# Encoder layer: recurrent and convolution mixer, then top-4 mixture of experts

A Trainium2 kernel in Tile, and a series of changes to it. Each change is traced through the code, then its result is given.

The kernel runs one encoder layer on 256 tokens of width 1024. `steps` holds the projections, branch products and output products; `run` splits each weight chunk into a high and a low part two steps ahead, multiplies them with `mm3`, and advances generators such as `factors` and `head` between products. Weight chunks pass through pools of `ck` tiles, and `load_ahead` starts expert weights, nearly all of them in the slots that the mixer's `hold` and `hold_c` tiles leave. Thirty-two experts are then processed in pairs, PSUM banks come from tags "a" (3 slots) and "b" (5 slots), and a `tc.If` block handles tokens beyond an expert's capacity. The framework derives the semaphores from the recorded reads and writes of each tile, and `tc.manual_schedule` keeps the listed engines in the written order.

## The inputs

The reference program's inputs, by name, type and shape:

~~~text
x: float32 [1, 256, 1024]
w_in: float32 [1, 1024, 6144]
conv_w: float32 [1, 3, 512]
p_a: float32 [1, 512, 1024]
hgrn_lb_logits: float32 [2, 2, 512]
hgrn_norm_w: float32 [1, 512]
p_b: float32 [1, 512, 1024]
w_o: float32 [1, 1024, 1024]
ln1_g: float32 [1, 1024]
ln1_b: float32 [1, 1024]
w_router: float32 [1, 1024, 32]
b_router: float32 [1, 32]
w1: float32 [1, 32, 1024, 2048]
b1: float32 [1, 32, 2048]
w2: float32 [1, 32, 1024, 1024]
b2: float32 [1, 32, 1024]
ln2_g: float32 [1, 1024]
ln2_b: float32 [1, 1024]
~~~

## The kernel

This version passes the check below. Parts that the changes do not touch are left out, as marked.

~~~python
from contextlib import ExitStack
import concourse.bass as bass
import concourse.tile as tile
from concourse import mybir
from concourse._compat import with_exitstack
from concourse.bass import ds
from concourse.masks import make_identity
F32 = mybir.dt.float32
BF16 = mybir.dt.bfloat16
I32 = mybir.dt.int32
U32 = mybir.dt.uint32
F32R = mybir.dt.float32r
AF = mybir.ActivationFunctionType
OP = mybir.AluOpType
AX = mybir.AxisListType
P = 128
T = 256
NT = T // P
DM = 1024
NK = DM // P
NH = 4
CH = 32
NCH = T // CH
NE = 32
TOPK = 4
DFF = 1024
CAP = 64
OFF = 1024.0
NA, NB, NC_, ND = 4, 9, 4, 4
DN_ALPHA = 2.0 ** 0.25
LIMIT = 7.0
SW_ALPHA = 1.702
LN_EPS = 1e-5
RMS_EPS = 1e-6
@with_exitstack
def encoder(ctx: ExitStack, tc: tile.TileContext, x, w_in, conv_w, p_a, lbl, norm_w, p_b, w_o, ln1_g, ln1_b,
# ... lines 37 to 44 left out
    const = ctx.enter_context(tc.tile_pool(name="const", bufs=1))
    psum = ctx.enter_context(tc.tile_pool(name="psum", bufs=4, space=bass.MemoryType.PSUM))
    chunks_a = ctx.enter_context(tc.tile_pool(name="chunks_a", bufs=NA, side="right"))
    mix_ctx = ExitStack()
    m1 = mix_ctx.enter_context(tc.tile_pool(name="operands", bufs=1))
    sp = mix_ctx.enter_context(tc.tile_pool(name="split", bufs=3))
    m2_ctx = ExitStack()
    mp = m2_ctx.enter_context(tc.tile_pool(name="mixer", bufs=1))
    rt = ctx.enter_context(tc.tile_pool(name="routing", bufs=1, side="right"))
    chunks_b = ctx.enter_context(tc.tile_pool(name="chunks_b", bufs=NB, side="right"))
    chunks_c = ctx.enter_context(tc.tile_pool(name="chunks_c", bufs=NC_, side="right"))
    def bank(tag, name):
        return psum.tile([P, 512], F32, name=name, tag=tag, bufs={"a": 3, "b": 5}[tag])
    def rows_chunk(src, k, pool=chunks_a, cuts=1):
        ck = pool.tile([P, 2048], F32, name="ck")
        if k == 1:
            nc.sync.dma_start(ck, src)
            return ck
        v, src = ck.rearrange("p (k f) -> p k f", k=k), src.rearrange("(k p) f -> p k f", p=P)
        for i in range(cuts):
            ks = slice(i * k // cuts, (i + 1) * k // cuts)
            nc.sync.dma_start(v[:, ks], src[:, ks])
        return v
    xs = const.tile([P, NT, DM], F32, name="xs")
    nc.sync.dma_start(xs[:, 0, :], x[0:P, :])
    nc.sync.dma_start(xs[:, 1, :], x[P:T, :])
    xh = m1.tile([P, NK, T], F32R, name="xh", tag="xh")
    xl = m1.tile([P, NK, T], F32R, name="xl", tag="xl")
    yah = m1.tile([P, 4, T], F32R, name="yah", tag="yah")
    yal = m1.tile([P, 4, T], F32R, name="yal", tag="yal")
    ybh = m1.tile([P, 4, T], F32R, name="ybh", tag="ybh")
    ybl = m1.tile([P, 4, T], F32R, name="ybl", tag="ybl")
    NR = 64
    rows = mp.tile([NR, P], F32, name="rows")
    def load_rows():
        nc.sync.dma_start(rows[0:16, :], lbl.rearrange("a l (h d) -> (a l h) d", d=P))
        nc.sync.dma_start(rows[16:28, :], conv_w.rearrange("k (j d) -> (k j) d", d=P))
        nc.sync.dma_start(rows[28:32, :], norm_w.rearrange("a (h d) -> (a h) d", d=P))
        nc.sync.dma_start(rows[32:40, :], ln1_g.rearrange("a (k d) -> (a k) d", d=P))
        nc.sync.dma_start(rows[40:48, :], ln1_b.rearrange("a (k d) -> (a k) d", d=P))
        nc.sync.dma_start(rows[48:56, :], ln2_g.rearrange("a (k d) -> (a k) d", d=P))
        nc.sync.dma_start(rows[56:64, :], ln2_b.rearrange("a (k d) -> (a k) d", d=P))
    ident = const.tile([P, P], F32, name="ident")
    make_identity(nc, ident)
    mhalf = const.tile([P, 2], F32, name="mhalf")
    nc.vector.memset(mhalf, -0.5)
    seg = mp.tile([P, 2 * T], F32, name="seg")
    nc.vector.memset(seg, 1.0)
    nc.vector.memset(seg.rearrange("p (c t) -> p c t", t=CH)[:, :, 0:1], 0.0)
    smask_f = mp.tile([P, 2, NT, CH], F32, name="smask_f")
# ... lines 95 to 101 left out
    smask = mp.tile([P, 2, NT, CH], U32, name="smask")
    nc.vector.tensor_copy(smask, smask_f)
    tri = const.tile([P, P], BF16, name="tri")
# ... lines 105 to 109 left out
    ones_sq = const.tile([P, P], BF16, name="ones_sq")
    nc.vector.memset(ones_sq, 1.0)
    iota_e = const.tile([P, NE], F32, name="iota_e")
    nc.gpsimd.iota(iota_e, pattern=[[1, NE]], base=0, channel_multiplier=0, allow_small_or_imprecise_dtypes=True)
    iota_s = const.tile([P, CAP], F32, name="iota_s")
    nc.gpsimd.iota(iota_s, pattern=[[1, CAP]], base=-int(OFF), channel_multiplier=0,
                   allow_small_or_imprecise_dtypes=True)
    ones_row = const.tile([1, P], F32, name="ones_row")
    nc.vector.memset(ones_row, 1.0)
    stack = const.tile([P, NE], F32, name="stack")
# ... lines 120 to 122 left out
    sel = const.tile([96, NE], BF16, name="sel")
    nc.vector.tensor_copy(sel, stack[0:96, :])
    cols = const.tile([P, NR], F32, name="cols")
# ... lines 126 to 129 left out
    lb = mp.tile([P, 2, NH], F32, name="lb")
    oml = mp.tile([P, 2, NH], F32, name="oml")
    noml = mp.tile([P, 2, NH], F32, name="noml")
    def constants():
        cp = bank("b", "cp")
        nc.tensor.transpose(cp[:, 0:NR], rows, ident[0:NR, 0:NR])
        yield
        nc.vector.tensor_copy(cols, cp[:, 0:NR])
        lmax = mp.tile([P, 2, NH], F32, name="lmax")
        nc.vector.tensor_max(lmax, lg4[:, :, 0], lg4[:, :, 1])
        lex = mp.tile([P, 2, 2, NH], F32, name="lex")
        for l in range(2):
            nc.vector.tensor_sub(lex[:, :, l], lg4[:, :, l], lmax)
        nc.scalar.activation(lex, lex, AF.Exp)
        yield
        lsum = mp.tile([P, 2, NH], F32, name="lsum")
        nc.vector.tensor_add(lsum, lex[:, :, 0], lex[:, :, 1])
        nc.vector.reciprocal(lsum, lsum)
        nc.vector.tensor_mul(lb, lex[:, :, 0], lsum)
        nc.vector.tensor_scalar(oml, lb, -1.0, 1.0, op0=OP.mult, op1=OP.add)
        nc.vector.tensor_scalar(noml, oml, -1.0, None, op0=OP.mult)
        yield
    def mm3(dst, pairs, start, stop):
        todo = [(st[a], mv[b]) for a, b in ((0, 0), (0, 1), (1, 0)) for st, mv in pairs]
        for i, (st, mv) in enumerate(todo):
            mm(dst, st, mv, start=start and i == 0, stop=stop and i == len(todo) - 1, skip_group_check=True)
    def two_parts(hi, lo, src):
        nc.scalar.copy(hi, src)
        nc.vector.tensor_tensor(lo, src, hi, op=OP.subtract)
    assert (NB, NC_) == (9, 4)
    hold_c = [chunks_c.tile([P, 2048], F32, name="ck") for _ in range(NC_)]
# ... lines 161 to 166 left out
    hold = [chunks_b.tile([P, 2048], F32, name="ck") for _ in range(NB)]
    half_of = lambda n, i: hold[n][:, i * 1024:(i + 1) * 1024]
    dirs = lambda n, i: half_of(n, i).rearrange("p (d h t) -> p d h t", d=2, h=2)
    xx0, sig1, omf, qt, lf, sig0 = [dirs(*n) for n in ((2, 0), (2, 1), (3, 0), (4, 0), (4, 1), (7, 0))]
    kt = lf
    sig, xxs = [sig0, sig1], [xx0, sig0]
    dec = half_of(3, 1).rearrange("p (d t) -> p d t", d=2)
    kns = half_of(7, 1).rearrange("p (i d n e) -> p i d n e", i=2, d=2, n=NT)
    Ss = [hold[5 + i].rearrange("p (d c e) -> p d c e", d=2, c=NCH) for i in range(2)]
    gs = mp.tile([P, 2, 2, NCH], F32, name="gs")
    gr = mp.tile([P, 2, 2, NCH], F32, name="gr")
    vs = rt.tile([P, 2, NT, 2, P], F32, name="v", tag="xg")
    cfs = rt.tile([P, 2, 2, NT, CH], F32, name="cf", tag="oneh", bufs=2)
    ybs = [rt.tile([P, NT, P], F32, name="yb", tag=t, bufs=n) for t, n in (("oneh", 2), ("oh", 1))]
    nc.gpsimd.memset(dgs, 0.0)
    nc.gpsimd.memset(gs, 0.0)
    mxh = mxl = None
    op_, held = [], []
    steps, loads, loaded = [], [], []
    later, tasks, parts, last_use = [], [], {}, {}
    def add_load(load):
        loads.append(load)
        return len(loads) - 1
    def add_step(ck, view, shape, products, after=None, tiles=None):
        last_use[ck] = len(steps)
        steps.append((ck, view, shape, products, after, tiles))
    def load_on(n):
        while len(loaded) < len(loads) and (len(loaded) < NA or last_use[len(loaded) - NA] < n):
            loaded.append(loads[len(loaded)]())
    def split(n):
        ck, view, shape, _, _, tiles = steps[n]
        src = view(loaded[ck])
        if tiles:
            hi, lo = tiles()
        else:
            hi = sp.tile([P] + shape, F32R, name="hi")
            lo = sp.tile([P] + shape, F32R, name="lo")
        nc.scalar.copy(hi, src)
        nc.vector.tensor_tensor(lo, src, hi, op=OP.subtract)
        parts[n] = (hi, lo)
    ahead, PF = [], [8, 10, 26, 29, 34, 37, 39, 40, 42, 43, 47, 53, 58, 58]
    pools = {"a": chunks_a, "b": chunks_b, "c": chunks_c}
    ring = "b" * NB + "c" * NC_ + "a" * NA + "d" * ND
    turn = [0]
    def slot():
        turn[0] += 1
        return pools[ring[(turn[0] - 1) % len(ring)]]
    def load_w1_part(e, k):
        return rows_chunk(w1[e, k * P:(k + 1) * P, :], 1, slot())
    def load_w2_part(e, q):
        return rows_chunk(w2[e, 2 * q * P:(2 * q + 2) * P, :], 2, slot())
    def load_ahead():
        e, j = divmod(len(ahead), NK + 4)
        ahead.append(load_w1_part(e, j) if j < NK else load_w2_part(e, j - NK))
    def run(first, last):
        for n in range(first, last):
            if n + 2 < len(steps):
                split(n + 2)
                load_on(n + 3)
            todo, later[:] = later[:], []
            for f in todo:
                f()
            if len(ahead) < len(PF) and n >= PF[len(ahead)]:
                load_ahead()
            _, _, _, products, after, _ = steps[n]
            w = parts.pop(n)
            for i in range(2):
                products(w, i)
                if i and after:
                    later.append(after)
                for t in list(tasks):
                    if n + i / 2 >= t[0] and (2 * n + i) % t[2] == 0 and next(t[1], "end") == "end":
                        tasks.remove(t)
    def project(c0, after, natural=False):
        state = {}
        def half(h):
            def products(w, i):
                if h == 0 and i == 0:
                    state["ps"] = bank("a", "pj").rearrange("p (i f) -> p i f", i=2)
                pv = state["ps"]
                s = slice(i * P, (i + 1) * P)
                if natural:
                    pairs = [((xh[:, k, s], xl[:, k, s]), (w[0][:, k - 4 * h, :], w[1][:, k - 4 * h, :]))
                             for k in range(4 * h, 4 * h + 4)]
                else:
                    pairs = [((w[0][:, k - 4 * h, s], w[1][:, k - 4 * h, s]), (xh[:, k, :], xl[:, k, :]))
                             for k in range(4 * h, 4 * h + 4)]
                mm3(pv[:, i, :], pairs, h == 0 and i == 0, h == 1)
            return products
        ck = add_load(lambda: rows_chunk(w_in[:, c0:c0 + H2], NK, cuts=2 if c0 == 1536 else 1))
        for h in range(2):
            add_step(ck, lambda ck, h=h: ck[:, h * 4:h * 4 + 4, :], [4, H2], half(h),
                     (lambda: after(state["ps"])) if h else None)
    def got_q(p):
        def f(ps):
            hs = slice(2 * p, 2 * p + 2)
            nc.scalar.activation(qT[:, hs, :], ps, AF.Sigmoid)
            later.append(lambda: nc.vector.tensor_mul(qT[:, hs, :], qT[:, hs, :], ps))
        return f
    def got_f(p, d):
        def f(ps):
            nc.scalar.activation(sig[p][:, d], ps, AF.Sigmoid)
        return f
    def got_i(p):
        def f(ps):
            nc.scalar.copy(vs[:, p], ps.rearrange("p n (h e) -> p n h e", h=2))
        return f
    def factors(p):
        s = sig[p]
        for d in range(2):
            for h2 in range(2):
                h = 2 * p + h2
                nc.scalar.activation(lf[:, d, h2], s[:, d, h2], AF.Ln, bias=lb[:, d, h:h + 1],
                                     scale=oml[:, d, h:h + 1])
        yield
        yield
        lff = lf.rearrange("p d h t -> p d (h t)")
        nc.vector.tensor_tensor_scan(dec[:, 0, :], seg, lff[:, 0, :], 0.0, op0=OP.mult, op1=OP.add)
        yield
        nc.vector.tensor_tensor_scan(dec[:, 1, ::-1], seg, lff[:, 1, ::-1], 0.0, op0=OP.mult, op1=OP.add)
        for d in range(2):
            for h2 in range(2):
                h = 2 * p + h2
                nc.scalar.activation(omf[:, d, h2], s[:, d, h2], AF.Identity, bias=oml[:, d, h:h + 1],
                                     scale=noml[:, d, h:h + 1])
        yield
        yield
        p0, nchk = dec.ap[0], 2 * NCH
        b4 = dec.rearrange("p d (c t) -> p d c t", t=CH)
        bref = bass.AP(tensor=dec.tensor, offset=dec.offset + CH // 2 - 1, ap=[p0, [2 * T + 1, 2], [CH, nchk], [0, CH]])
        flat = lambda z: z.rearrange("p d h t -> p (d h t)")
        four = lambda z: z.rearrange("p d h (c t) -> p d (h c) t", t=CH)
        xx = xxs[p]
        nc.vector.tensor_tensor(four(xx), b4, bref, op=OP.subtract)
        at = lambda i: [dec[:, d].rearrange("p (h c t) -> p h c t", h=2, t=CH)[:, :, :, i if d == 0 else CH - 1 - i]
                        for d in range(2)]
        mid, end = at(CH // 2 - 1), at(CH - 1)
        for d in range(2):
            nc.vector.tensor_tensor(gr[:, d], end[d], mid[d], op=OP.subtract)
            now, was = (slice(1, NCH), slice(0, NCH - 1)) if d == 0 else (slice(0, NCH - 1), slice(1, NCH))
            nc.vector.tensor_tensor(gs[:, d, :, now], mid[d][:, :, now], gr[:, d, :, was], op=OP.add)
        yield
        yield
        qb = qT[:, None, 2 * p:2 * p + 2, :].to_broadcast([P, 2, 2, T])
        nc.scalar.activation(gs, gs, AF.Exp)
        nc.scalar.activation(flat(qt), flat(xx), AF.Exp)
        yield
        nc.scalar.activation(flat(kt), flat(xx), AF.Exp, scale=-1.0)
        yield
        nc.vector.tensor_mul(qt, qt, qb)
        yield
        nc.vector.tensor_mul(kt, kt, omf)
        yield
        yield
        nc.vector.tensor_tensor(four(xx), four(qt), gs.rearrange("p d h c -> p d (h c)")[:, :, :, None]
                                .to_broadcast([P, 2, 2 * NCH, CH]), op=OP.mult)
        yield
    def head(h):
# ... lines 325 to 377 left out
        ss = mp.tile([P, NT], F32, name="ss", bufs=2)
# ... lines 379 to 382 left out
        rs = mp.tile([P, NT], F32, name="rs", bufs=2)
# ... lines 384 to 395 left out
        two_parts(ybh[:, h, :], ybl[:, h, :], yt)
    def got_c(p):
        def f(ps):
            nc.scalar.copy(cc, ps)
            nc.gpsimd.memset(z[:, :, 0:1], 0.0)
            nc.gpsimd.memset(z[:, :, T + 1:T + 2], 0.0)
        return f
    def got_h(p):
        def f(ps):
            nc.vector.tensor_mul(z[:, :, 1:T + 1], cc, ps)
            def conv():
                for i in range(2):
                    j = 2 * p + i
                    nc.scalar.activation(cc[:, i], z[:, i, 0:T], AF.Copy, scale=taps[:, 0, j:j + 1])
                    for n in (1, 2):
                        nc.vector.scalar_tensor_tensor(cc[:, i], z[:, i, n:n + T], taps[:, n, j:j + 1], cc[:, i],
                                                       op0=OP.mult, op1=OP.add)
            later.append(conv)
        return f
    def got_b(p):
        def f(ps):
            nc.vector.tensor_mul(cc, cc, ps)
            later.append(lambda: two_parts(yah[:, 2 * p:2 * p + 2, :], yal[:, 2 * p:2 * p + 2, :], cc))
        return f
    def got_g(p):
        def f(ps):
            hs = slice(2 * p, 2 * p + 2)
            nc.scalar.activation(gwT[:, hs, :], ps, AF.Sigmoid)
            def silu():
                for i in range(2):
                    h = 2 * p + i
                    nc.vector.scalar_tensor_tensor(gwT[:, h, :], gwT[:, h, :], nw[:, h:h + 1], ps[:, i, :],
                                                   op0=OP.mult, op1=OP.mult)
            later.append(silu)
        return f
    def got_gate(q, i):
        return lambda ps: nc.scalar.activation(sg[q][:, i], ps, AF.Sigmoid)
    wr = const.tile([P, NK, NE], F32, name="wr")
    br_col = mp.tile([NE, 1], F32, name="br_col")
    bsp = const.tile([96, 2 * DM], BF16, name="bsp")
    rrow = const.tile([P, 2, NE], F32, name="rrow")
    def load_small():
        nc.sync.dma_start(wr, w_r.rearrange("(k p) e -> p k e", p=P))
        nc.sync.dma_start(br_col, b_r.rearrange("a e -> e a"))
        yield
    def biases():
        def load(src):
            bf = half_of(8, len(bfs) % 2)[0:96]
            for r in range(3):
                nc.sync.dma_start(bf[r * NE:(r + 1) * NE, :], src)
            return bf
        bfs = []
        for i in range(2):
            bfs.append(load(b1[:, i * DM:(i + 1) * DM]))
        yield
        for i in range(2):
            bf, dst = bfs[i], bsp[:, i * DM:(i + 1) * DM]
            nc.scalar.copy(dst, bf)
            yield
            for n in (2 * NE, NE):
                nc.vector.tensor_tensor(bf[0:n], bf[0:n], dst[0:n], op=OP.subtract)
                yield
                nc.scalar.copy(dst[0:n], bf[0:n])
            yield
    def router_constants():
        gb = cols[:, 32:48].rearrange("p (i k) -> p k i", i=2)
        pe_ = bank("b", "pe_")
        for k in range(NK):
            g = slice(k % 4 * NE, (k % 4 + 1) * NE)
            mm(pe_[g, 0:2], wr[:, k, :], gb[:, k, :], start=k < 4, stop=k >= 4)
        yield
        nc.vector.tensor_tensor(wr, wr, g1c[:, :, None].to_broadcast([P, NK, NE]), op=OP.mult)
        rcol = mp.tile([P, 2], F32, name="rcol")
        nc.vector.tensor_copy(rcol, pe_[:, 0:2])
        nc.vector.tensor_add(rcol[0:NE, 1:2], rcol[0:NE, 1:2], br_col)
        yield
        pr_ = bank("b", "pr_")
        for i in range(2):
            mm(pr_[:, i * NE:(i + 1) * NE], rcol[:, 1 - i:2 - i].to_broadcast([P, P]), stack, start=True, stop=True)
        yield
        nc.vector.tensor_copy(rrow, pr_[:, 0:2 * NE].rearrange("p (i e) -> p i e", i=2))
        yield
    def branch(q, i):
        w, yh, yl = ((p_a, yah, yal), (p_b, ybh, ybl))[i]
        state = {}
        if q % 2 == 0:
            branch_ck[i] = add_load(lambda: rows_chunk(w[:, q // 2 * 512:(q // 2 + 1) * 512], 4))
        def products(wp, jj):
            if jj == 0:
                state["ps"] = bank("a", "ab").rearrange("p (i t) -> p i t", i=2)
            s = slice(jj * P, (jj + 1) * P)
            mm3(state["ps"][:, jj, :], [((wp[0][:, k, s], wp[1][:, k, s]), (yh[:, k, :], yl[:, k, :]))
                                        for k in range(4)], jj == 0, True)
        def after():
            nc.vector.tensor_mul(sg[q][:, i], sg[q][:, i], state["ps"])
            if i:
                nc.vector.tensor_tensor(sg[q][:, 0], sg[q][:, 0], sg[q][:, 1], op=OP.add)
                two_parts(mxh[:, 2 * q:2 * q + 2, :], mxl[:, 2 * q:2 * q + 2, :], sg[q][:, 0])
        add_step(branch_ck[i], lambda ck: ck[:, :, (q % 2) * H2:(q % 2 + 1) * H2], [4, H2], products, after)
    branch_ck = {}
    def out_step(k):
        if k % 2 == 0:
            branch_ck["o"] = add_load(lambda: rows_chunk(w_o[k * P:(k + 2) * P, :], 2))
        def products(w, tt):
            if k >= 4:
                if tt:
                    held.append((k, w))
                return
            if k == 0 and tt == 0:
                op_.extend([bank("b", f"op{n}{i}") for i in range(2)] for n in range(NT))
            for i in range(2):
                c, s = slice(i * 512, (i + 1) * 512), slice(tt * P, (tt + 1) * P)
                mm3(op_[tt][i], [((mxh[:, k, s], mxl[:, k, s]), (w[0][:, c], w[1][:, c]))], k == 0, False)
        tiles = None
        if k >= 6:
            tags = ("yah", "yal") if k == 6 else ("ybh", "ybl")
            tiles = lambda: [m1.tile([P, 1024], F32R, name=f"wo{k}{i}", tag=t) for i, t in enumerate(tags)]
        add_step(branch_ck["o"], lambda ck: ck[:, k % 2, :], [1024], products, None, tiles)
    gate = lambda q, i: project(4096 + i * DM + q * H2, got_gate(q, i))
    for p in range(2):
        project(1536 + p * H2, got_q(p))
        for d in range(2):
            project(2048 + d * 512 + p * H2, got_f(p, d))
        project(3072 + p * H2, got_i(p), natural=True)
        project(3584 + p * H2, got_g(p))
    for q in range(3):
        for i in range(2):
            gate(q, i)
    for p in range(2):
        project(512 + p * H2, got_c(p))
        project(1024 + p * H2, got_h(p))
        project(p * H2, got_b(p))
    for i in range(2):
        gate(3, i)
    n_in = len(steps)
    for q in range(4):
        for i in range(2):
            branch(q, i)
    n_br = len(steps)
    for k in range(NK):
        out_step(k)
    tasks += [[0.5, constants(), 1], [3, load_small(), 2], [7, factors(0), 1], [14, head(0), 1],
              [16.5, head(1), 1], [20.5, factors(1), 1], [28, head(2), 1], [30.5, head(3), 1], [28, biases(), 3],
              [44, router_constants(), 2]]
    ENG = {mybir.EngineType.SP, mybir.EngineType.PE, mybir.EngineType.Activation, mybir.EngineType.DVE,
           mybir.EngineType.Pool}
    with tc.manual_schedule(engines=ENG):
        loaded.append(loads[0]())
        load_rows()
        load_on(0)
        tps = [bank("ab"[kk % 2], "tp").rearrange("p (k t) -> p k t", k=2) for kk in range(NK // 2)]
        for tt in range(NT):
            for k in range(NK):
                nc.tensor.transpose(tps[k // 2][:, k % 2, tt * P:(tt + 1) * P], xs[:, tt, k * P:(k + 1) * P], ident)
        for kk in range(NK // 2):
            two_parts(xh[:, 2 * kk:2 * kk + 2, :], xl[:, 2 * kk:2 * kk + 2, :], tps[kk])
            if kk == 1:
                split(0)
        split(1)
        run(0, n_in)
        mxh = m1.tile([P, NK, T], F32R, name="mxh", tag="xh")
        mxl = m1.tile([P, NK, T], F32R, name="mxl", tag="xl")
        run(n_in, n_br + 4)
        assert not tasks
    m2_ctx.close()
    run(n_br + 4, n_br + NK)
    def wo_part(tt, i, part):
        c, s = slice(i * 512, (i + 1) * 512), slice(tt * P, (tt + 1) * P)
        for k, w in part:
            mm3(op_[tt][i], [((mxh[:, k, s], mxl[:, k, s]), (w[0][:, c], w[1][:, c]))], False, k == NK - 1)
    def moe_tile(n):
        shape, dt, bufs = {"g": ([P, 512], F32, 1), "s": ([P, 512], F32, 1), "a": ([P, 512], F32, 1),
                           "aT": ([P, 4, P], F32, 1), "gT": ([P, 2, NT, P], F32, 1),
                           "ys0": ([P, 512], F32, 1), "ys1": ([P, 512], F32, 1),
                           "gated": ([P, NT, 3, CAP], F32, 1), "xg": ([P, NK, 2 * CAP], F32, 1),
                           "oneh": ([P, NT, 2, CAP], F32, 2)}[n]
        return (rt if n in ("xg", "oneh") else ep).tile(shape, dt, name=n, tag=n, bufs=bufs)
    def swiglu(gl, ln):
        g, s, a = moe_tile("g"), moe_tile("s"), moe_tile("a")
        nc.vector.tensor_scalar(g, gl, LIMIT, None, op0=OP.min)
        nc.scalar.activation(s, g, AF.Sigmoid, scale=SW_ALPHA)
        nc.vector.tensor_tensor(g, g, s, op=OP.mult)
        nc.vector.tensor_scalar(a, ln, LIMIT, -LIMIT, op0=OP.min, op1=OP.max)
        nc.vector.scalar_tensor_tensor(a, a, 1.0, g, op0=OP.add, op1=OP.mult)
        return a
    def bias_mm(dst, e, lo, n=512, start=True, **kw):
        mm(dst, sel[:, e:e + 1].to_broadcast([96, CAP]), bsp[:, lo:lo + n], start=start, stop=False, **kw)
    def first_layer(e, xg, c1, aT=None):
        e2 = e % 2
# ... lines 585 to 605 left out
    def norm_factors(stats, tag):
        nf = rt.tile([P, 4], F32, name=f"nf{tag}")
        mu, var, ve, rs = (nf[:, i:i + 1] for i in range(4))
        nc.vector.bn_aggr(nf[:, 0:2], stats)
        nc.vector.tensor_scalar(ve, var, LN_EPS, None, op0=OP.add)
        nc.gpsimd.tensor_tensor(rs, ve, mhalf[:, 0:1], op=OP.pow)
        return mu, rs
    zn = xs
    msk = rt.tile([P, NT, NE], BF16, name="msk")
    mx = rt.tile([P, NT, 8], F32, name="mx")
    oh = rt.tile([P, NT * TOPK, NE], F32, name="oh", tag="oh")
    pos = const.tile([P, NT, NE], F32, name="pos")
    oneh0 = moe_tile("oneh")
    g0 = [None, None]
    def gather0(tt, ks=range(NK)):
        for k in ks:
            if tt == 0 and k % 4 == 0:
                g0[k // 4] = bank("b", f"g0{k}")
            mm(g0[k // 4][:, k % 4 * P:(k % 4 + 1) * P], zn[:, tt, k * P:(k + 1) * P],
               oneh0[:, tt].rearrange("p e s -> p (e s)"), start=tt == 0 and k % 4 == 0, stop=tt == 1,
               skip_group_check=True)
    def route(tt):
        hT = rt.tile([P, NK, P], F32, name="hT", tag="xg")
        st = rt.tile([P, 2, 6], F32, name=f"st1{tt}")
        for i in range(2):
# ... lines 631 to 633 left out
            if i:
                mu, rs = norm_factors(st, f"1{tt}")
                nm = rt.tile([P, 2], F32, name=f"nm{tt}")
# ... lines 637 to 650 left out
        r4 = rt.tile([P, P], F32, name="r4")
# ... lines 652 to 656 left out
        lg = rt.tile([P, NE], F32, name="lg")
# ... lines 658 to 662 left out
        ix = rt.tile([P, 8], U32, name="ix")
        nc.vector.max(mx[:, tt, :], lg)
        nc.vector.max_index(ix, mx[:, tt, :], lg)
        ixf = rt.tile([P, TOPK], F32, name="ixf")
# ... lines 667 to 712 left out
    def gathered(gp, xg, kk):
        for k4 in range(4):
            k = 4 * kk + k4
            src = gp[:, k4 * P:(k4 + 1) * P]
            if kk:
                nc.scalar.activation(xg[:, k, :], src, AF.Identity, bias=b1c[:, k:k + 1], scale=g1c[:, k:k + 1])
            else:
                nc.vector.tensor_scalar(xg[:, k, :], src, g1c[:, k:k + 1], b1c[:, k:k + 1], op0=OP.mult, op1=OP.add)
    mix_ctx.close()
    ep = ctx.enter_context(tc.tile_pool(name="experts", bufs=1, reuse_waits="tile"))
    pools["d"] = ctx.enter_context(tc.tile_pool(name="chunks_d", bufs=ND, side="right", reuse_waits="tile"))
    acc = ep.tile([P, NT, DM], F32, name="acc")
# ... lines 725 to 727 left out
    gt = const.tile([P, NT, NE], F32, name="gt")
    gov = const.tile([P, NT, NE], F32, name="gov")
    over_i = const.tile([1, 1], I32, name="over_i")
    def gates():
        e4 = rt.tile([P, NT, TOPK], F32, name="e4")
        nc.vector.tensor_tensor(e4, mx[:, :, 0:TOPK], mx[:, :, 0:1].to_broadcast([P, NT, TOPK]), op=OP.subtract)
        nc.scalar.activation(e4, e4, AF.Exp)
        s4 = rt.tile([P, NT], F32, name="s4")
# ... lines 736 to 745 left out
        over = rt.tile([1, 2], F32, name="over")
# ... lines 747 to 749 left out
    def load_w1(e):
        return [load_w1_part(e, k) if i >= n_ahead else ahead[i] for k, i in ((k, e * 12 + k) for k in range(NK))]
    def load_w2(e):
        return [load_w2_part(e, q) if i >= n_ahead else ahead[i] for q, i in ((q, e * 12 + NK + q) for q in range(4))]
    n_ahead = len(ahead)
    def row_b(cols_, half):
        ps = bank("b", "row_b")
        for k4 in range(4):
            k = half * 4 + k4
            mm(ps[:, k4 * P:(k4 + 1) * P], cols_[:, k:k + 1].to_broadcast([P, P]), ident, start=True, stop=True)
        return ps
    def places(g):
        es = slice(2 * g, 2 * g + 2)
        oneh = moe_tile("oneh")
        nc.vector.tensor_tensor(oneh, iota_s[:, None, None, :].to_broadcast([P, NT, 2, CAP]),
                                pos[:, :, es, None].to_broadcast([P, NT, 2, CAP]), op=OP.is_equal)
        return oneh
# ... lines 767 to 777 left out
    def weighted(g, oneh):
        es = slice(2 * g, 2 * g + 2)
        gated = moe_tile("gated")
        nc.vector.tensor_tensor(gated[:, :, 0:2], oneh, gt[:, :, es, None].to_broadcast([P, NT, 2, CAP]), op=OP.mult)
        nc.vector.tensor_copy(gated[:, :, 2], gated[:, :, 0])
        return gated
    def scatter_weights(gated):
        tp = bank("b", "gtp").rearrange("p (o n t) -> p o n t", o=2, n=NT)
        for tt in range(NT):
            for o in range(2):
                nc.tensor.transpose(tp[:, o, tt, :], gated[:, tt, o:o + 2].rearrange("p e s -> p (e s)"), ident)
        gT = moe_tile("gT")
        nc.scalar.copy(gT, tp)
        return gT
    def second_layer(e, y, aT, c2, kts=range(NK)):
        for kt in kts:
            hh, j = kt // 4, kt % 4
            for half in range(2):
                ct = half ^ (e % 2)
                mm(y[half][ct * 64:(ct + 1) * 64, :], aT[:, j, hh * 64:(hh + 1) * 64],
                   c2[kt // 2][:, kt % 2, half * 512:(half + 1) * 512], start=kt == 0, stop=kt == NK - 1)
    def outputs(y):
        ys = [moe_tile("ys0"), moe_tile("ys1")]
        for half in range(2):
            nc.scalar.copy(ys[half], y[half])
        return ys
    def combine(g, ys, gT, part):
        for tt, half in [(tt, half) for tt in range(NT) for half in range(2)][part]:
            cb = bank("b", "cb")
            mm(cb, gT[:, half, tt, :], ys[half], start=True, stop=True)
            s = slice(half * 512, (half + 1) * 512)
            if g == 0:
                nc.vector.tensor_copy(acc[:, tt, s], cb)
            else:
                nc.vector.tensor_add(acc[:, tt, s], acc[:, tt, s], cb)
    b2r = ep.tile([NE, DM], F32, name="b2r")
    nc.scalar.dma_start(b2r, b2)
    gmT = ep.tile([NE, T], F32, name="gmT")
    def gates_across():
        gm = rt.tile([P, NT, NE], F32, name="gm", tag="r4")
        nc.vector.tensor_sub(gm, gt, gov)
        tp = bank("b", "gmtp")
        for tt in range(NT):
            nc.tensor.transpose(tp[0:NE, tt * P:(tt + 1) * P], gm[:, tt, :], ident)
        nc.vector.tensor_copy(gmT, tp[0:NE, 0:T])
    def residual(i):
        s = slice(i * 512, (i + 1) * 512)
        g_b, b_b = row_b(g1c, i), row_b(b1c, i)
        for tt in range(NT):
            t = moe_tile("sa"[tt])
            nc.vector.tensor_tensor(t, zn[:, tt, s], g_b, op=OP.mult)
            nc.vector.tensor_tensor(t, t, b_b, op=OP.add)
            nc.vector.scalar_tensor_tensor(acc[:, tt, s], t, DN_ALPHA, acc[:, tt, s], op0=OP.mult, op1=OP.add)
        for tt in range(NT):
            bb = bank("b", "bb")
            mm(bb, gmT[:, tt * P:(tt + 1) * P], b2r[:, s], start=True, stop=True)
            nc.vector.tensor_add(acc[:, tt, s], acc[:, tt, s], bb)
    LAST = NE // 2 - 1
    before = None
    with tc.manual_schedule(engines=ENG):
        for g in range(LAST):
            oneh, xg = nxt
            y = [bank("b", f"y{i}") for i in range(2)] if g == 0 else None
            for e in (2 * g, 2 * g + 1):
                c1, c2 = load_w1(e), load_w2(e)
                if e % 2:
                    gated, oneh1 = weighted(g, oneh), places(g + 1)
                f = first_layer(e, xg, c1) if e else f0
                for _ in range(3 if e else 2):
                    next(f)
                if e % 2:
                    nxt = oneh1, gather(oneh1)
                elif e:
                    combine(*before, slice(0, 3))
                else:
                    gates()
                aT = next(f)
                if e % 2:
                    gT = scatter_weights(gated)
                elif e:
                    combine(*before, slice(3, 4))
                    y = [bank("b", f"y{i}") for i in range(2)]
                second_layer(e, y, aT, c2)
                if e == 0:
                    gates_across()
                if e in (8, 10):
                    residual(e // 2 - 4)
                if e == 12:
                    more = nc.values_load(over_i[0:1, 0:1], min_val=0, max_val=1)
            before = g, outputs(y), gT
    ea, eb_ = NE - 2, NE - 1
    oneh, xg = nxt
    c1a = load_w1(ea)
    gb2, ys = (slot().tile([P, 2048], F32, name="ck").rearrange("p (i f) -> p i f", i=2) for _ in range(2))
    c1b, c2a = load_w1(eb_), load_w2(ea)
    assert "a" not in [ring[(turn[0] + i) % len(ring)] for i in range(-4, 4)]
    c2b = []
    for q in range(4):
        c2b.append(rows_chunk(w2[eb_, 2 * q * P:(2 * q + 2) * P, :], 2, slot(), cuts=2 if q == 3 else 1))
    ya, aTa = [bank("b", "ya")] * 2, ys[:, 0, 512:1024].rearrange("p (j s) -> p j s", j=4)
    fa, fb = first_layer(ea, xg, c1a, aTa), first_layer(eb_, xg, c1b)
    with tc.manual_schedule(engines=ENG):
        for j, cols_ in enumerate((g2c, b2c)):
            for i in range(2):
                nc.scalar.copy(gb2[:, j, i * 512:(i + 1) * 512], row_b(cols_, i))
        gated = weighted(LAST, oneh)
        for _ in range(3):
            next(fa)
        combine(*before, slice(0, 4))
        gT = scatter_weights(gated)
        next(fb)
        next(fb)
        next(fa)
        next(fb)
        second_layer(ea, ya, aTa, c2a, range(4))
        aTb = next(fb)
        second_layer(ea, ya, aTa, c2a, range(4, NK))
        for half in range(2):
            h = slice(half * 64, (half + 1) * 64)
            nc.scalar.copy(ys[h, half, 0:512], ya[half][h, :])
    with tc.If(more > 0):
        with tc.For_i(0, NE, 1) as e:
            gcol = ep.tile([P, NT, 1], F32, name="gcol")
            nc.vector.tensor_copy(gcol, gov[:, :, ds(e, 1)])
            def bias(src, lo, dst):
                r = ep.tile([1, 512], F32, name="br", tag="g")
                nc.sync.dma_start(r, src[ds(e, 1), lo:lo + 512])
                mm(dst, ones_row, r, start=True, stop=False)
            for tt in range(NT):
                hT2 = rt.tile([P, NK, P], F32, name="hT2", tag="xg")
                for kk in range(2):
                    tp = bank("a", "rhtp")
                    for k4 in range(4):
                        k = kk * 4 + k4
                        nc.tensor.transpose(tp[:, k4 * P:(k4 + 1) * P], zn[:, tt, k * P:(k + 1) * P], ident)
                    gathered(tp, hT2, kk)
                hb = [bank("b", f"rb{i}") for i in range(4)]
                for i in range(4):
                    bias(b1, i * 512, hb[i])
                for k in range(NK):
                    ck = rows_chunk(w1[ds(e, 1), k * P:(k + 1) * P, :].rearrange("a p f -> (a p) f"), 1)
                    for i in range(4):
                        mm(hb[i], hT2[:, k, :], ck[:, i * 512:(i + 1) * 512], start=False, stop=k == NK - 1)
                aT2 = rt.tile([P, NK, P], F32, name="aT2", tag="xg")
                for ct in range(2):
                    a = swiglu(hb[ct], hb[2 + ct])
                    tp = bank("a", "ratp")
                    for j in range(4):
                        nc.tensor.transpose(tp[:, j * P:(j + 1) * P], a[:, j * P:(j + 1) * P], ident)
                    nc.scalar.copy(aT2[:, ct * 4:ct * 4 + 4, :], tp.rearrange("p (j s) -> p j s", j=4))
                yb = [bank("a", f"ryb{i}") for i in range(2)]
                for i in range(2):
                    bias(b2, i * 512, yb[i])
                for q in range(4):
                    ck = rows_chunk(w2[ds(e, 1), 2 * q * P:(2 * q + 2) * P, :].rearrange("a p f -> (a p) f"), 2)
                    for k2 in range(2):
                        for i in range(2):
                            mm(yb[i], aT2[:, 2 * q + k2, :], ck[:, k2, i * 512:(i + 1) * 512], start=False,
                               stop=q == 3 and k2 == 1)
                for i in range(2):
                    s = slice(i * 512, (i + 1) * 512)
                    nc.vector.scalar_tensor_tensor(acc[:, tt, s], yb[i], gcol[:, tt, :], acc[:, tt, s], op0=OP.mult,
                                                   op1=OP.add)
    yb = [bank("a", "yb") for _ in range(2)]
    st2 = [ep.tile([P, 2, 6], F32, name=f"st2{tt}") for tt in range(NT)]
    nf = [ep.tile([P, 4], F32, name=f"nf2{tt}") for tt in range(NT)]
    cbs = [[], []]
    rows_of = lambda odd, half: slice((half ^ odd) * 64, ((half ^ odd) + 1) * 64)
    acch, accl = (slot().tile([P, NT, DM], F32R, name="ck") for _ in range(2))
    identr = ep.tile([P, P], F32R, name="identr")
    def join(tt, odd, cs=slice(0, 512)):
        for half in range(2):
            h = rows_of(odd, half)
            if not odd:
                cbs[tt].append(bank("b", "cb"))
            mm(cbs[tt][half][:, cs], gT[h, half, tt, :], ys[h, half, cs], start=not odd, stop=odd == 1,
               skip_group_check=True)
    def sum_so_far(tt):
        for half in range(2):
            for part in (acch, accl):
                mm(cbs[tt][half], identr, part[:, tt, half * 512:(half + 1) * 512], start=False, stop=False,
                   skip_group_check=True)
    def first_pass(tt, half):
        s = slice(half * 512, (half + 1) * 512)
        nc.vector.scalar_tensor_tensor(acc[:, tt, s], cbs[tt][half], nf[tt][:, 0:1], gb2[:, 0, s], op0=OP.subtract,
                                       op1=OP.mult)
    def second_pass(tt, half):
        s = slice(half * 512, (half + 1) * 512)
        nc.vector.scalar_tensor_tensor(acc[:, tt, s], acc[:, tt, s], nf[tt][:, 3:4], gb2[:, 1, s], op0=OP.mult,
                                       op1=OP.add)
        (nc.sync if half else nc.scalar).dma_start(out[tt * P:(tt + 1) * P, s], acc[:, tt, s])
    with tc.manual_schedule(engines=ENG):
        nc.scalar.copy(identr, ident)
        for tt in range(NT):
            two_parts(acch[:, tt], accl[:, tt], acc[:, tt, :])
        second_layer(eb_, yb, aTb, c2b, range(2))
        join(0, 0)
        join(1, 0)
        second_layer(eb_, yb, aTb, c2b, range(2, 4))
        sum_so_far(0)
        sum_so_far(1)
        second_layer(eb_, yb, aTb, c2b, range(4, NK))
        for i in range(2):
            cs = slice(i * 256, (i + 1) * 256)
            nc.scalar.copy(ys[rows_of(1, 0), 0, cs], yb[0][rows_of(1, 0), cs])
            nc.vector.tensor_copy(ys[rows_of(1, 1), 1, cs], yb[1][rows_of(1, 1), cs])
        for tt in range(NT):
            for i in range(2):
                join(tt, 1, slice(i * 256, (i + 1) * 256))
        for tt in range(NT):
            for half in range(2):
                nc.vector.bn_stats(st2[tt][:, half, :], cbs[tt][half])
            nc.vector.bn_aggr(nf[tt][:, 0:2], st2[tt])
            nc.vector.tensor_scalar(nf[tt][:, 2:3], nf[tt][:, 1:2], LN_EPS, None, op0=OP.add)
            nc.gpsimd.tensor_tensor(nf[tt][:, 3:4], nf[tt][:, 2:3], mhalf[:, 0:1], op=OP.pow)
        for tt in range(NT):
            for half in range(2):
# ... lines 995 to 997 left out
_INS = ["x", "w_in", "conv_w", "p_a", "hgrn_lb_logits", "hgrn_norm_w", "p_b", "w_o", "ln1_g", "ln1_b",
        "w_router", "b_router", "w1", "b1", "w2", "b2", "ln2_g", "ln2_b"]
_OUTS = [((1, 256, 1024), "float32")]
def kernel(**inputs):
# ... lines 1002 to 1005 left out
    from concourse.bass_utils import run_bass_kernel_spmd as _run
    nc = _bacc.Bacc("TRN2", target_bir_lowering=False, num_devices=1, dynamic_dma_scratch_size=1024)
    arrays, args = {}, []
    for name in _INS:
        a = _np.ascontiguousarray(inputs[name])
        arrays[f"in_{name}_dram"] = a
        args.append(nc.dram_tensor(f"in_{name}_dram", a.shape, _mybir.dt.from_np(a.dtype), kind="ExternalInput").ap())
    for i, (shape, dtype) in enumerate(_OUTS):
        dt = _mybir.dt.from_np(_np.dtype(dtype))
        args.append(nc.dram_tensor(f"out_{i}_dram", shape, dt, kind="ExternalOutput").ap())
# ... lines 1016 to 1021 left out
~~~

## The check

Each version is built for the chip and then run in the instruction-level simulator with its race detector on. The run must end, and the outputs must be finite and agree with the reference within bounds. A version can fail by a data race (a PSUM bank conflict among them), a semaphore race, a deadlock, NaN or inf, wrong values, a read of memory that it has not written, or a refusal by the build. The simulator fills memory that was never written with NaN and refuses most reads of bytes that still belong to an earlier tile. Tile gives a tile its slot at its first write; tiles of one tag take their slots in the order in which the code first writes them, while other ready work may be reordered; a deadlock over slots is found when the kernel is built.

## Change 1, to the kernel above

~~~diff
--- before.py
+++ after.py
@@ -253,7 +253,7 @@
                              for k in range(4 * h, 4 * h + 4)]
                 mm3(pv[:, i, :], pairs, h == 0 and i == 0, h == 1)
             return products
-        ck = add_load(lambda: rows_chunk(w_in[:, c0:c0 + H2], NK, cuts=2 if c0 == 1536 else 1))
+        ck = add_load(lambda: rows_chunk(w_in[:, c0:c0 + H2], NK, cuts=4 if c0 == 1536 else 1))
         for h in range(2):
             add_step(ck, lambda ck, h=h: ck[:, h * 4:h * 4 + 4, :], [4, H2], half(h),
                      (lambda: after(state["ps"])) if h else None)
~~~

The change raises `cuts` from 2 to 4 for the `w_in` load at column 1536, so `rows_chunk` fills that chunk with four DMAs instead of two. Two things are to be checked: whether the four `ks` slices together cover all `NK` blocks of `ck` exactly once, and whether `split(0)` and `split(1)` each wait for every DMA that writes the half of `ck` they read.

`rows_chunk` computes `ks = slice(i * k // cuts, (i + 1) * k // cuts)`. With `k` equal to `NK`, which is 8, and `cuts` equal to 4, the slices are 0:2, 2:4, 4:6 and 6:8. Each block is named once and all eight are named. The four DMAs write one tile `ck`, so `chunks_a` gives up one slot, and only the load with `c0 == 1536` is affected.

The two steps of that projection view `ck[:, h * 4:h * 4 + 4, :]`. `split(0)` reads blocks 0:4, which the first two DMAs write, and `split(1)` reads blocks 4:8, which the last two write; no DMA crosses block 4. `loaded.append(loads[0]())` issues all four before either split, so `nc.scalar.copy(hi, src)` and the subtraction are recorded as readers of those writes. The Trainium skill (DMA: Bandwidth & Descriptors) says that a shared queue does not order completion and that the full semaphore count does. Each split waits for the completion of both DMAs it reads, in whatever order they land.

Verdict: it passes the check.

Result: the version passed the check.

## Change 2, to the kernel above

~~~diff
--- before.py
+++ after.py
@@ -179,7 +179,6 @@
     cfs = rt.tile([P, 2, 2, NT, CH], F32, name="cf", tag="oneh", bufs=2)
     ybs = [rt.tile([P, NT, P], F32, name="yb", tag=t, bufs=n) for t, n in (("oneh", 2), ("oh", 1))]
     nc.gpsimd.memset(dgs, 0.0)
-    nc.gpsimd.memset(gs, 0.0)
     mxh = mxl = None
     op_, held = [], []
     steps, loads, loaded = [], [], []
@@ -204,7 +203,7 @@
         nc.scalar.copy(hi, src)
         nc.vector.tensor_tensor(lo, src, hi, op=OP.subtract)
         parts[n] = (hi, lo)
-    ahead, PF = [], [8, 10, 26, 29, 34, 37, 39, 40, 42, 43, 47, 53, 58, 58]
+    ahead, PF = [], [8, 26, 31, 32, 35, 36, 40, 41, 42, 47, 47, 53, 58, 58]
     pools = {"a": chunks_a, "b": chunks_b, "c": chunks_c}
     ring = "b" * NB + "c" * NC_ + "a" * NA + "d" * ND
     turn = [0]
~~~

The change removes the `memset` of `gs` and replaces most of the step numbers in `PF` at which `load_ahead` is called. Two things are to be checked: whether every element of `gs` is written before the `AF.Exp` activation reads it, and whether each slot that `load_ahead` takes at its `PF` step can be released by the readers of any tile that holds it without a circular wait.

`gs` has the shape `[P, 2, 2, NCH]` with `NCH` equal to 8, which is 32 columns per partition. In `factors` it is written by `nc.vector.tensor_tensor(gs[:, d, :, now], ...)`. For `d == 0`, `now` is `slice(1, NCH)`; for `d == 1` it is `slice(0, NCH - 1)`. Each direction covers seven of eight chunks for two heads, so 28 columns are written.

The other four, `gs[:, 0, :, 0]` and `gs[:, 1, :, 7]`, were filled only by the removed memset. `nc.scalar.activation(gs, gs, AF.Exp)` reads all 32. In `factors(0)` it therefore reads four columns that were never written, and the later multiply spreads them into `four(xx)`.

In `PF`, thirteen of the fourteen entries keep their step or move later; the sixth moves from 37 to 36. These entries only time weight loads into `ck` tiles, and none of those loads writes `gs`. The first place decides: `factors(0)`, whose task starts at step 7, reads memory that nothing has written.

Verdict: it reads memory that it has not written, or goes out of bounds.

Result: the version read memory that it had not written, or went out of bounds.

~~~text
RuntimeError: Attempt to read data for sbuf tensor gs_152 (id: 41) accessed memory that's partially uninitialized
~~~

## Change 3, to the kernel above

~~~diff
--- before.py
+++ after.py
@@ -862,7 +862,7 @@
                     gates_across()
                 if e in (8, 10):
                     residual(e // 2 - 4)
-                if e == 12:
+                if e == 99:
                     more = nc.values_load(over_i[0:1, 0:1], min_val=0, max_val=1)
             before = g, outputs(y), gT
     ea, eb_ = NE - 2, NE - 1
@@ -889,12 +889,9 @@
         next(fb)
         next(fa)
         next(fb)
-        second_layer(ea, ya, aTa, c2a, range(4))
+        second_layer(ea, ya, aTa, c2a, range(2))
         aTb = next(fb)
-        second_layer(ea, ya, aTa, c2a, range(4, NK))
-        for half in range(2):
-            h = slice(half * 64, (half + 1) * 64)
-            nc.scalar.copy(ys[h, half, 0:512], ya[half][h, :])
+    more = nc.values_load(over_i[0:1, 0:1], min_val=0, max_val=1)
     with tc.If(more > 0):
         with tc.For_i(0, NE, 1) as e:
             gcol = ep.tile([P, NT, 1], F32, name="gcol")
@@ -941,22 +938,18 @@
     yb = [bank("a", "yb") for _ in range(2)]
     st2 = [ep.tile([P, 2, 6], F32, name=f"st2{tt}") for tt in range(NT)]
     nf = [ep.tile([P, 4], F32, name=f"nf2{tt}") for tt in range(NT)]
-    cbs = [[], []]
+    cbs = []
     rows_of = lambda odd, half: slice((half ^ odd) * 64, ((half ^ odd) + 1) * 64)
-    acch, accl = (slot().tile([P, NT, DM], F32R, name="ck") for _ in range(2))
-    identr = ep.tile([P, P], F32R, name="identr")
+    def sum_so_far(tt):
+        cbs.append([bank("b", "cb") for _ in range(2)])
+        for half in range(2):
+            mm(cbs[tt][half], ident, acc[:, tt, half * 512:(half + 1) * 512], start=True, stop=False,
+               skip_group_check=True)
     def join(tt, odd, cs=slice(0, 512)):
         for half in range(2):
             h = rows_of(odd, half)
-            if not odd:
-                cbs[tt].append(bank("b", "cb"))
-            mm(cbs[tt][half][:, cs], gT[h, half, tt, :], ys[h, half, cs], start=not odd, stop=odd == 1,
+            mm(cbs[tt][half][:, cs], gT[h, half, tt, :], ys[h, half, cs], start=False, stop=odd == 1,
                skip_group_check=True)
-    def sum_so_far(tt):
-        for half in range(2):
-            for part in (acch, accl):
-                mm(cbs[tt][half], identr, part[:, tt, half * 512:(half + 1) * 512], start=False, stop=False,
-                   skip_group_check=True)
     def first_pass(tt, half):
         s = slice(half * 512, (half + 1) * 512)
         nc.vector.scalar_tensor_tensor(acc[:, tt, s], cbs[tt][half], nf[tt][:, 0:1], gb2[:, 0, s], op0=OP.subtract,
@@ -967,15 +960,17 @@
                                        op1=OP.add)
         (nc.sync if half else nc.scalar).dma_start(out[tt * P:(tt + 1) * P, s], acc[:, tt, s])
     with tc.manual_schedule(engines=ENG):
-        nc.scalar.copy(identr, ident)
-        for tt in range(NT):
-            two_parts(acch[:, tt], accl[:, tt], acc[:, tt, :])
+        second_layer(ea, ya, aTa, c2a, range(2, 4))
+        sum_so_far(0)
+        second_layer(ea, ya, aTa, c2a, range(4, NK))
+        sum_so_far(1)
+        for half in range(2):
+            h = rows_of(0, half)
+            nc.scalar.copy(ys[h, half, 0:512], ya[half][h, :])
         second_layer(eb_, yb, aTb, c2b, range(2))
         join(0, 0)
+        second_layer(eb_, yb, aTb, c2b, range(2, 4))
         join(1, 0)
-        second_layer(eb_, yb, aTb, c2b, range(2, 4))
-        sum_so_far(0)
-        sum_so_far(1)
         second_layer(eb_, yb, aTb, c2b, range(4, NK))
         for i in range(2):
             cs = slice(i * 256, (i + 1) * 256)
~~~

The change moves `values_load` of `over_i` to just before `tc.If`, defers most of `ea`'s second layer past it, and seeds `cbs` from `acc` through `ident`. Two things are to be checked: whether `more` is bound from `over_i` as `gates` wrote it, and whether `ya` keeps its partial sums while the `If` body and `cbs` take "b" banks without a deadlock.

`LAST` is 15, so `e` in the loop runs from 0 to 29 and `if e == 99:` is never true. The new `values_load` binds `more` directly before `with tc.If(more > 0):`, and `gates()` is called at `e == 0`, well ahead of it. The first place holds.

`ya` is one bank of tag "b", which has five. Its remaining products and its copies into `ys` now stand behind the block, so four banks are free when the block is due. The body makes `hb`, four banks of tag "b", for each of two `tt`: eight tiles that rotate through all five slots. An `If` is scheduled as one unit, so it needs five free at its start.

`ya` is freed by its copies into `ys`. They need `second_layer(ea, ya, aTa, c2a, range(4, NK))`, which the tensor engine reaches after `sum_so_far(0)`. That call reads `acc[:, 0]`, which the block's `scalar_tensor_tensor` writes. The block waits for `ya`, and `ya` waits for the block: a deadlock.

Verdict: it deadlocks.

Result: the version deadlocked.

~~~text
DeadlockException: Deadlock detected!
Tile rb0_6664 (needed by I-6630, BassTileConditionalBlock from kernel.py::895) is waiting for a slot of tag 'b' of pool 'psum' (bufs=5); only 1 of that tag's slots is held (by ya_6457), but this control-flow block can't start until as many are free as its body uses.
If the tiles on a line above must be live at the same time, raise bufs= for their tag or give some of them another tag.
  line 1011, in kernel: with _tile.TileContext(nc) as tc:
~~~

## Change 4, to the kernel above

~~~diff
--- before.py
+++ after.py
@@ -889,12 +889,8 @@
         next(fb)
         next(fa)
         next(fb)
-        second_layer(ea, ya, aTa, c2a, range(4))
+        second_layer(ea, ya, aTa, c2a, range(2))
         aTb = next(fb)
-        second_layer(ea, ya, aTa, c2a, range(4, NK))
-        for half in range(2):
-            h = slice(half * 64, (half + 1) * 64)
-            nc.scalar.copy(ys[h, half, 0:512], ya[half][h, :])
     with tc.If(more > 0):
         with tc.For_i(0, NE, 1) as e:
             gcol = ep.tile([P, NT, 1], F32, name="gcol")
@@ -941,22 +937,18 @@
     yb = [bank("a", "yb") for _ in range(2)]
     st2 = [ep.tile([P, 2, 6], F32, name=f"st2{tt}") for tt in range(NT)]
     nf = [ep.tile([P, 4], F32, name=f"nf2{tt}") for tt in range(NT)]
-    cbs = [[], []]
+    cbs = []
     rows_of = lambda odd, half: slice((half ^ odd) * 64, ((half ^ odd) + 1) * 64)
-    acch, accl = (slot().tile([P, NT, DM], F32R, name="ck") for _ in range(2))
-    identr = ep.tile([P, P], F32R, name="identr")
+    def sum_so_far(tt):
+        cbs.append([bank("b", "cb") for _ in range(2)])
+        for half in range(2):
+            mm(cbs[tt][half], ident, acc[:, tt, half * 512:(half + 1) * 512], start=True, stop=False,
+               skip_group_check=True)
     def join(tt, odd, cs=slice(0, 512)):
         for half in range(2):
             h = rows_of(odd, half)
-            if not odd:
-                cbs[tt].append(bank("b", "cb"))
-            mm(cbs[tt][half][:, cs], gT[h, half, tt, :], ys[h, half, cs], start=not odd, stop=odd == 1,
+            mm(cbs[tt][half][:, cs], gT[h, half, tt, :], ys[h, half, cs], start=False, stop=odd == 1,
                skip_group_check=True)
-    def sum_so_far(tt):
-        for half in range(2):
-            for part in (acch, accl):
-                mm(cbs[tt][half], identr, part[:, tt, half * 512:(half + 1) * 512], start=False, stop=False,
-                   skip_group_check=True)
     def first_pass(tt, half):
         s = slice(half * 512, (half + 1) * 512)
         nc.vector.scalar_tensor_tensor(acc[:, tt, s], cbs[tt][half], nf[tt][:, 0:1], gb2[:, 0, s], op0=OP.subtract,
@@ -967,15 +959,17 @@
                                        op1=OP.add)
         (nc.sync if half else nc.scalar).dma_start(out[tt * P:(tt + 1) * P, s], acc[:, tt, s])
     with tc.manual_schedule(engines=ENG):
-        nc.scalar.copy(identr, ident)
-        for tt in range(NT):
-            two_parts(acch[:, tt], accl[:, tt], acc[:, tt, :])
+        second_layer(ea, ya, aTa, c2a, range(2, 4))
+        sum_so_far(0)
+        second_layer(ea, ya, aTa, c2a, range(4, NK))
+        sum_so_far(1)
+        for half in range(2):
+            h = rows_of(0, half)
+            nc.scalar.copy(ys[h, half, 0:512], ya[half][h, :])
         second_layer(eb_, yb, aTb, c2b, range(2))
         join(0, 0)
+        second_layer(eb_, yb, aTb, c2b, range(2, 4))
         join(1, 0)
-        second_layer(eb_, yb, aTb, c2b, range(2, 4))
-        sum_so_far(0)
-        sum_so_far(1)
         second_layer(eb_, yb, aTb, c2b, range(4, NK))
         for i in range(2):
             cs = slice(i * 256, (i + 1) * 256)
~~~

The change defers the rest of `ea`'s second layer and the `ys` copies past `tc.If`, and starts `cbs` from `acc` in `sum_so_far` before `join`. Two things are to be checked: whether `ya` keeps its partial sums while the `If` body and `cbs` take "b" banks without a deadlock, and whether `join` accumulates onto the sums that `sum_so_far` started in each bank.

`ya, aTa = [bank("b", "ya")] * 2, ...` takes a single bank of tag "b", and `bank` gives that tag `bufs` 5. After the change only blocks 0 and 1 of `ea` are multiplied before `tc.If`; the rest, and the reads of `ya` that end its life, follow it. Four slots remain. Inside the block, `hb` takes four tiles of tag "b" in each of two `tt` passes, eight in turn over five slots, and the block is scheduled as one unit, so it starts only when five are free.

The fifth comes back after `nc.scalar.copy(ys[h, half, 0:512], ya[half][h, :])`. This copy needs blocks 4 to 7, whose matmuls stand behind `sum_so_far(0)`. Those sums read `acc`, which the block updates. The circle is closed, and the build deadlocks.

At the second place, `sum_so_far` starts each full bank with `start=True`, and each `join` follows with `start=False`, so it would add onto those sums. `ya` and four `cb` banks also fit in five. Neither matters, since the block never starts.

Verdict: it deadlocks.

Result: the version deadlocked.

~~~text
DeadlockException: Deadlock detected!
Tile rb0_6664 (needed by I-6630, BassTileConditionalBlock from kernel.py::894) is waiting for a slot of tag 'b' of pool 'psum' (bufs=5); only 1 of that tag's slots is held (by ya_6471), but this control-flow block can't start until as many are free as its body uses.
If the tiles on a line above must be live at the same time, raise bufs= for their tag or give some of them another tag.
  line 1010, in kernel: with _tile.TileContext(nc) as tc:
~~~
